# A change to a kernel

A Trainium2 kernel in raw Bass. Each change is traced through the code before it is run; then its result is given, and at the end why.

## The inputs

From the reference program:

~~~python
D_MODEL = 1024
BATCH = 1
SEQ = 256
DEPTH = 1
D_MIX = D_MODEL
ATTN_HEAD_DIM = 64
ATTN_HEADS = (D_MIX // 2) // ATTN_HEAD_DIM
ATTN_KV_HEADS = 2
ATTN_WIDTH = ATTN_HEADS * ATTN_HEAD_DIM
ATTN_KV_WIDTH = ATTN_KV_HEADS * ATTN_HEAD_DIM
WINDOW = 128
BLOCK = 128
ROPE_THETA = 10000.0
GLA_HEADS = 4
GLA_WIDTH = D_MIX - ATTN_WIDTH
GLA_DV = GLA_WIDTH // GLA_HEADS
GLA_DK = GLA_DV // 2
GLA_QK_WIDTH = GLA_HEADS * GLA_DK
GLA_GATE_RANK = 16
GLA_GATE_TAU = 16.0
GLA_CHUNK = 64
D_FF = 2816
PLE_DIM = 256
EPS = 1e-6
IN_SIZES = (ATTN_WIDTH, ATTN_KV_WIDTH, ATTN_KV_WIDTH,
            GLA_QK_WIDTH, GLA_QK_WIDTH, GLA_WIDTH, GLA_GATE_RANK, GLA_WIDTH)
D_IN = sum(IN_SIZES)
DEPTH_2 = 2
N_AB_LAYERS = (DEPTH_2 + 1) // 2
N_C_LAYERS = DEPTH_2 // 2
M_HEADS = 4
M_QK_DIM = 64
M_V_DIM = 128
M_CHUNK = 64
GATE_SOFTCAP = 15.0
G_HEADS = 4
G_K_DIM = 128
G_V_DIM = 128
G_CHUNK = 64
SHORT_CONV = 4
C_HEADS = 8
C_K_DIM = D_MODEL // C_HEADS
C_V_DIM = D_MODEL // C_HEADS
C_CHUNK = 32
def setup_inputs(seed=0):
    out = dict(first_inputs(seed))
    for name, value in second_inputs(seed + 1).items():
        if name != "x":
            out[name + "_2"] = value
    return out
def setup_inputs(seed=0):
    import zlib
    import numpy as np
    out = dict(_drawn_inputs(seed))
    spreads = {}
    factors = {'q_norm': 6.104,
     'k_norm': 5.215,
     'attn_sinks': 31.34,
     'ple_gate_norm': 3.801,
     'ffn_conv_b_2': 2.739}
    for name, (base, spread) in spreads.items():
        noise = np.random.default_rng([zlib.crc32(name.encode()), seed]).standard_normal(out[name].shape)
        drawn = base * np.exp(spread * noise) if base else spread * noise
        out[name] = __import__('jax').numpy.asarray(drawn.astype(out[name].dtype))
    for name, factor in factors.items():
        out[name] = (out[name] * factor).astype(out[name].dtype)
    return out
~~~

## The kernel

This version passes the check below. Parts that the changes do not touch are left out, as marked.

~~~python
from contextlib import ExitStack
import numpy as np
import concourse.bass as bass
from concourse import mybir
F32 = mybir.dt.float32
F32R = mybir.dt.float32r
U32 = mybir.dt.uint32
ALU = mybir.AluOpType
ACT = mybir.ActivationFunctionType
AX_X = mybir.AxisListType.X
P = 128
SEQ = 256
NT = SEQ // P
D = 1024
# ... lines 15 to 19 left out
BANK = 512
# ... lines 21 to 23 left out
EPS = 1e-6
# ... lines 25 to 27 left out
LEVELS = [64, 32, 16, 8, 4, 2, 1]
# ... lines 29 to 57 left out
    def did(self, engine, name):
        assert name not in self.made, name
        self.count[engine] = self.count.get(engine, 0) + 1
        self.made[name] = (f"{engine}_done", self.count[engine])
        return self.sem(f"{engine}_done"), 1
    def after(self, name):
        if self.numbered is None:
            return self.sem("pe_done"), 1
        s, n = self.numbered[name]
        return self.sem(s), n
def build(nc, A, out, numbered, stop=None):
    const_at, _ = shape_constants()
    ctx = ExitStack()
    with ctx:
        steps = Steps(nc, ctx, numbered)
        after = steps.after
        def sb(name, shape, dt=F32):
            return ctx.enter_context(nc.sbuf_tensor(name, shape, dt))
        def sem(name):
            return ctx.enter_context(nc.semaphore(name))
# ... lines 78 to 89 left out
        arena = sb("arena", [P, 13824])
        psum = ctx.enter_context(nc.psum_tensor("psum", [P, 8, BANK], F32))
# ... lines 92 to 94 left out
            def take(self, n, parts=P):
                a = self.tile[0:parts, self.n:self.n + n]
                self.n += n
                assert self.n <= self.tile.shape[1], self.n
                return a
        few = Columns(small)
        def bank(b, a=0, n=BANK):
            return psum[:, b, a:a + n]
        def cst(name, n=P):
            return const[:, const_at[name]:const_at[name] + n]
        ident = cst("ident")
# ... lines 106 to 114 left out
        lo_done = sem("lo_done")
        used = sem("used")
# ... lines 117 to 153 left out
        def gain_of(dve, name):
            n, value = gain_at[name]
            dve.wait_ge(gains_in[n % 2], value)
            return gain[:, n % 2, :]
# ... lines 158 to 160 left out
        FFN = SWIGLU + CONVFF
        first_slot, total_slots = {}, 0
# ... lines 163 to 204 left out
        def split_hi(act, p, shape=(4, 512), i=0):
            if p % 2 == 0:
                act.wait_ge(loaded[(p // 2) % RING], 32 * (p // 2 // RING + 1) + 32 * i)
            if not (isinstance(i, int) and p + 2 * RING * i < RING):
                act.wait_ge(used, p - RING + 1 + 2 * RING * i)
            r, hi, _ = piece_of(p, shape)
            nc.scalar.activation(hi, r, ACT.Copy).then_inc(hi_done, 1)
        def split_lo(dve, p, shape=(4, 512), i=0):
            dve.wait_ge(hi_done, p + 1 + 2 * RING * i)
            r, hi, lo = piece_of(p, shape)
            nc.vector.tensor_tensor(lo, r, hi.bitcast(F32), ALU.subtract).then_inc(lo_done, 1)
        def pool_split_lo(pool, p, shape=(4, 512)):
            pool.wait_ge(lo_done, p)
            pool.wait_ge(hi_done, p + 1)
            r, hi, lo = piece_of(p, shape)
            nc.gpsimd.tensor_tensor(lo, r, hi.bitcast(F32), ALU.subtract).then_inc(lo_done, 1)
# ... lines 221 to 227 left out
        def pe_turn(pe, X, t, b, to, tile, ready):
            pe.wait_ge(*after(ready))
            for c in range(4):
                last = nc.tensor.transpose(bank(to, c * P, P), tile[:, t, b * BANK + c * P:b * BANK + c * P + P], ident)
            last.then_inc(*steps.did("pe", f"{X}.T{t}{b}"))
# ... lines 233 to 235 left out
        def act_turn(act, X, t, b, at):
            src, hi, _ = turned(t, b, at)
            act.wait_ge(*after(f"{X}.T{t}{b}"))
            nc.scalar.activation(hi, src, ACT.Copy).then_inc(*steps.did("act", f"{X}.xh{t}{b}"))
        def dve_turn(dve, X, t, b, at):
            src, hi, lo = turned(t, b, at)
            dve.wait_ge(*after(f"{X}.xh{t}{b}"))
            nc.vector.tensor_tensor(lo, src, hi.bitcast(F32), ALU.subtract).then_inc(*steps.did("dve", f"{X}.xl{t}{b}"))
        half_power = few.take(64)
        def pool_rstd(pool, name, total, n, count, scratch):
            nc.gpsimd.tensor_scalar(scratch, total, 1.0 / count, EPS, ALU.mult, ALU.add)\
                .then_inc(*steps.did("pool", f"{name}.mean"))
            pool.wait_ge(*after(f"{name}.mean"))
            nc.gpsimd.tensor_tensor(scratch, scratch, half_power[:, 0:n], ALU.pow)\
                .then_inc(*steps.did("pool", name))
# ... lines 251 to 393 left out
        def pe_between(pe, X, piece=None):
# ... lines 395 to 409 left out
        def pe_piece(pe, p, hi, lo, start, i=0, tile=None):
            pe.wait_ge(lo_done, p + 1 + 2 * RING * i)
            wh, wl = weights(p, 1, D)
            for t, b in BANKS:
                if tile in (None, t):
                    tok, col = slice(t * P, t * P + P), slice(b * BANK, b * BANK + BANK)
# ... lines 416 to 418 left out
        def pe_last_pieces(pe, X, p, parts, start=False):
            for t, b in BANKS:
                tok, col = slice(t * P, t * P + P), slice(b * BANK, b * BANK + BANK)
# ... lines 422 to 431 left out
        def pe_out(pe, part, k, tile=None):
            if k == 0 and tile is None:
                wait_turned(pe, part, 0)
            pe_piece(pe, 2 * first_slot[part] + k, xh[:, k, :], xl[:, k, :], k == 0, tile=tile)
        def pe_out_last(pe, part):
            wait_turned(pe, part, 1)
            first = 6 if part == "ple" else 4
# ... lines 439 to 441 left out
        def pe_unit(pe, p, rows=(), columns=(), shape=(4, 512), which=(0, 1, 2, 3), tile=None):
# ... lines 443 to 457 left out
        def out_splits(split, eng, part, which):
            for k in which:
                split(eng, 2 * first_slot[part] + k, (2, D))
# ... lines 461 to 463 left out
        def pe_gate_up(pe, n, g, q, p, i):
            if not isinstance(g, int) or n * GROUPS + g >= 2:
                pe.wait_ge(hid_lo, g + n * GROUPS - 1)
            for k in range(4):
# ... lines 468 to 471 left out
                for kk in range(2):
                    kc = 2 * k + kk
                    for c in range(2):
                        for j in range(2):
                            col = slice(256 * j + 128 * c, 256 * j + 128 * c + 128)
# ... lines 477 to 508 left out
        def act_hidden(act, n, g, q, p, i):
            G0 = n * GROUPS
            first = isinstance(g, int) and g == 0
# ... lines 512 to 546 left out
        def act_hid_hi(act, n, g, q, p, i):
# ... lines 548 to 550 left out
            nc.scalar.activation(hidh[:, q], hp[:, q], ACT.Copy).then_inc(hid_hi, 1)
        def dve_hid_lo(dve, n, g, q):
            dve.wait_ge(hid_hi, g + n * GROUPS + 1)
            nc.vector.tensor_tensor(hidl[:, q], hp[:, q], hidh[:, q].bitcast(F32), ALU.subtract).then_inc(hid_lo, 1)
# ... lines 555 to 618 left out
        def rows(a):
# ... lines 620 to 623 left out
        def first_pieces(split, eng, st, which):
            for k in which if st in stages else ():
                if st in ("ple", "ab"):
                    first, shape = (2 * first_slot["emb"], (2, D)) if st == "ple" else (2 * first_slot["ab"], (8, 16))
# ... lines 628 to 631 left out
        def unit(w, *cols):
            wv = w.rearrange("(k p) n -> p k n", p=P)
            width = sum(b - a for a, b in cols)
            if len(cols) == 1:
                a, b = cols[0]
                return [((4, width), [(slice(2 * m, 2 * m + 2), wv[:, 4 * k + 2 * m:4 * k + 2 * m + 2, a:b])
                                      for m in range(2)]) for k in range(2)]
            (a, b), (c, d) = cols
            return [((4, width), [((ALL, ALL, slice(0, b - a)), wv[:, 4 * k:4 * k + 4, a:b]),
                                  ((ALL, ALL, slice(b - a, width)), wv[:, 4 * k:4 * k + 4, c:d])]) for k in range(2)]
        def wide(w):
            wv = w.rearrange("(k p) n -> p k n", p=P)
            return [[((2, D), [(slice(c, c + 1), wv[:, k + c:k + c + 1, :]) for c in range(2)])] for k in range(0, wv.shape[1], 2)]
        w_in, w_ple, ab_in, c_in = A["w_in"][0], A["ple_w_gate"][0], A["ab_w_in_2"][0], A["c_w_in_2"][0]
        PROJ = {
            "mix0": [unit(w_in, (AQ, AK)), unit(w_in, (AK, GK)), unit(w_in, (GK, GV), (GR, GO)),
                     unit(w_in, (GV, GR)), unit(w_in, (GO, GO + 512))],
            "mix0o": wide(A["w_out"][0]),
            "emb": wide(A["ple_w_proj"][0]),
            "ple": wide(w_ple),
            "abo": wide(A["ab_w_out_2"][0]),
            "hgo": wide(A["c_w_out_2"][0]),
            "ab": [[((8, 16), [((ALL, ALL, slice(8 * m, 8 * m + 8)), ab_in.rearrange("(k p) n -> p k n", p=P)[:, :, a:a + 8])
# ... lines 655 to 661 stand in the diff
            for slots in PROJ[part]:
                for shape, loads in slots:
                    sp_slot(sp, s, 0, shape, loads)
                    s += 1
        def piece_at(part, u):
            return 2 * (first_slot[part] + 2 * u)
        mix = nrm
# ... lines 669 to 676 left out
        a_ss, a_r = few.take(20), few.take(20)
        a_max, a_neg, a_den, a_exs = few.take(16), few.take(16), few.take(16), few.take(16)
        def pe_a_proj(pe):
            X = "mix0"
            pe_between(pe, X, lambda t, k: pe_unit(pe, piece_at(X, 0), rows=[(0, 512, [bank(0), bank(1)], (True, True))],
                                                   which=(k,), tile=t))
            pe_params(pe)
            pe_unit(pe, piece_at(X, 1), rows=[(0, 256, [bank(2, 0, 256), bank(3, 0, 256)], (True, True))],
                    columns=[(256, bank(4, 0, 256), True), (384, bank(4, 256, 256), False)])
            pe.wait_ge(*after("params"))
            pe_unit(pe, piece_at(X, 2), columns=[(0, bank(5, 0, 256), True), (128, bank(5, 256, 256), False)],
                    rows=[(256, 272, [bank(6, 0, 16), bank(6, 16, 16)], (True, False))], shape=(4, 272))
        def act_a_rows(act):
            act.wait_ge(used, piece_at("mix0", 2))
            sq = sqa.rearrange("p (t n) -> p t n", t=NT)
            nc.scalar.activation(sq[:, :, 0:512], psum[:, 0:2, :], ACT.Square).then_inc(*steps.did("act", "a.sq"))
            nc.scalar.activation(sq[:, :, 512:640], psum[:, 2:4, 0:128], ACT.Square).then_inc(*steps.did("act", "a.sk"))
            nc.scalar.activation(av, psum[:, 2:4, 128:256], ACT.Copy).then_inc(*steps.did("act", "a.v"))
        def pool_a(pool):
            pool.wait_ge(*after("a.ss"))
            pool_rstd(pool, "a.r", a_ss, 20, 64, a_r)
        def dve_a_sums(dve):
            sq = sqa.rearrange("p (t n) -> p t n", t=NT)
            ss = a_ss.rearrange("p (t k) -> p t k", t=NT)
            dve.wait_ge(*after("a.sk"))
            nc.vector.tensor_reduce(ss, sq.rearrange("p t (k d) -> p t k d", d=64), AX_X, ALU.add)\
                .then_inc(*steps.did("dve", "a.ss"))
        def dve_a_rows(dve):
# ... lines 705 to 721 left out
            for name, n, out_, heads in (("k", kn, kr, 2), ("q", qn, qr, 8)):
# ... lines 723 to 734 left out
                nc.vector.tensor_tensor(o[:, :, :, lo], o[:, :, :, lo], t_, ALU.subtract).then_inc(*steps.did("dve", f"a.{name}4"))
# ... lines 736 to 738 left out
                nc.vector.tensor_tensor(o[:, :, :, hi], o[:, :, :, hi], t_, ALU.add).then_inc(*steps.did("dve", f"a.{name}r"))
# ... lines 740 to 755 left out
        def act_a_turned(act):
            act.wait_ge(*after("a.T"))
            nc.scalar.activation(rows(qT), psum[:, 0:2, :], ACT.Copy).then_inc(*steps.did("act", "a.qT"))
# ... lines 759 to 831 left out
        def pe_a_out(pe):
            def products(t, groups):
                for k in range(8):
                    hd = (k % 4) * 2 + k // 4
# ... lines 836 to 864 left out
        ones = few.take(1)
# ... lines 866 to 932 left out
        def dve_level_l(dve, X, n, half, q, k, e, l, ready=()):
            blocks = lambda a: a.rearrange("p (m r) -> p m r", r=2 * half)
            left, right = slice(0, half), slice(half, 2 * half)
            for name in ready:
                dve.wait_ge(*after(name))
            dve.wait_ge(*after(f"{X}.e{n}"))
            nc.vector.tensor_tensor(blocks(l)[:, :, right], blocks(q)[:, :, right], blocks(e)[:, :, right], ALU.mult)\
                .then_inc(*steps.did("dve", f"{X}.l{n}r"))
            nc.vector.tensor_tensor(blocks(l)[:, :, left], blocks(k)[:, :, left], blocks(e)[:, :, left], ALU.mult)\
                .then_inc(*steps.did("dve", f"{X}.l{n}"))
        def act_level(act, X, n, e):
            act.wait_ge(*after(f"{X}.x{n}"))
            nc.scalar.activation(e, e, ACT.Exp).then_inc(*steps.did("act", f"{X}.e{n}"))
        ALL_LEVELS = [P] + LEVELS
# ... lines 947 to 1219 left out
        by_t = lambda a: a.rearrange("p (t n) -> p t n", t=NT)
        heads4 = lambda a: a.rearrange("p (t k d) -> p t k d", t=NT, d=P)
        ones_sq = ones.broadcast_to([P, P])
        def spread_heads(a, t=None):
            return a.rearrange("p (t k) -> p t k", k=4).unsqueeze(3).broadcast_to([P, a.shape[1] // 4, 4, P])
# ... lines 1225 to 1231 left out
        def pe_conv_unit(pe, name, ready=()):
# ... lines 1233 to 1257 left out
            def piece(t, k):
                if k == 0:
                    for m in range(2):
                        pe.wait_ge(lo_done, ab_p["small"] + m + 1)
                        wh, wl = weights(ab_p["small"] + m, 4, 16)
                        for kk in range(4):
                            kc = 4 * m + kk
                            tok = slice(t * P, t * P + P)
                            last = three(bank(7, t * 16, 16), xh[:, kc, tok], xl[:, kc, tok], wh[:, kk, :], wl[:, kk, :],
                                         start=(kc == 0 and t == 0), stop=(kc == KC - 1))
                        if t == 1:
                            last.then_inc(used, 1)
                pe_unit(pe, ab_p["mv"], rows=[(0, 512, [bank(0), bank(1)], (True, True))], which=(k,), tile=t)
# ... lines 1271 to 1476 left out
        def per_tile(pe, b, lhs, rhs, name):
            for t in range(NT):
                for x in range(4):
                    last = nc.tensor.matmul(bank(b + t, x * P, P), lhs(t, x), rhs(t, x), start=True, stop=True)
            last.then_inc(*steps.did("pe", name))
        tok_head = lambda a: lambda t, x: a[:, t * 512 + x * P:t * 512 + x * P + P]
        head_tok = lambda a: lambda t, x: a[:, x * 256 + t * P:x * 256 + t * P + P]
# ... lines 1484 to 1503 left out
        SOLVE = LEVELS[::-1][1:]
# ... lines 1505 to 1540 left out
        def dve_delta_level(dve, n):
            four = lambda a: a.rearrange("p (k n) -> p k n", k=4)
            mask = cst(f"level{SOLVE[n]}").unsqueeze(1).broadcast_to([P, 4, P])
            half = lambda a, t: a[:, t * 512:t * 512 + 512]
# ... lines 1545 to 1576 left out
        def dve_delta_prep(dve):
            four = lambda a: a.rearrange("p (k n) -> p k n", k=4)
# ... lines 1579 to 1584 left out
        def dve_delta_out(dve):
            four = lambda a: a.rearrange("p (k n) -> p k n", k=4)
# ... lines 1587 to 1659 left out
        def act_ab(act):
# ... lines 1661 to 1687 left out
            act.wait_ge(*after("m.ss"))
            nc.scalar.activation(dE, dE0, ACT.Copy).then_inc(*steps.did("act", "dE"))
            S("dg", (0, 1))
            act.wait_ge(used, ab_p["mo"] + 4)
            act.wait_ge(*after("dk.ss"))
            nc.scalar.activation(by_t(arena[:, 9216:10240]), psum[:, 6:8, :], ACT.Sigmoid).then_inc(*steps.did("act", "m.sig"))
            S("dg", (2,))
            for name, dst, b in (("kT2", kT2, 4), ("kbT", kbT, 6), ("qT2", qT2, 2)):
                act.wait_ge(*after(f"{name}.T"))
                nc.scalar.activation(rows(dst), psum[:, b:b + 2, :], ACT.Copy).then_inc(*steps.did("act", name))
# ... lines 1698 to 1700 left out
            act.wait_ge(used, ab_p["dg"] + 4)
            act.wait_ge(*after("dat"))
            nc.scalar.activation(by_t(gtmp), psum[:, 6:8, :], ACT.Silu).then_inc(*steps.did("act", "d.gate"))
# ... lines 1704 to 1708 left out
            nc.scalar.activation(by_t(d_sq), mix[:, :, 512:1024], ACT.Square).then_inc(*steps.did("act", "d.osq"))
# ... lines 1710 to 1713 left out
        def dve_ab(dve):
# ... lines 1715 to 1722 left out
            nc.vector.tensor_copy(gcum, bank(7, 0, 16)).then_inc(*steps.did("dve", "gate.col"))
# ... lines 1724 to 1739 left out
            dve.wait_ge(lo_done, ab_p["mo"] + 3)
# ... lines 1741 to 1747 left out
            nc.vector.tensor_tensor(heads4(kb), heads4(krow), spread_heads(gbeta), ALU.mult).then_inc(*steps.did("dve", "kb"))
# ... lines 1749 to 1757 left out
            dve.wait_ge(lo_done, ab_p["dg"] + 3)
# ... lines 1759 to 1762 left out
            for t in range(NT):
                dve_turn(dve, "abo", t, 1, 6 + t)
            dve.wait_ge(lo_done, 2 * first_slot["abo"] + 6)
            out_splits(split_lo, dve, "abo", (6, 7))
            first_pieces(split_lo, dve, "ffn2", (0, 1))
        def pool_ab(pool, gains):
            next_gain(pool, gains)
            pool_ab_masks(pool)
            pool_delta(pool)
            next_gain(pool, gains)
# ... lines 1773 to 2017 stand in the diff
            out_splits(split_hi, act, "hgo", (6, 7))
            first_pieces(split_hi, act, "ffn3", (0, 1))
        def dve_hg(dve):
            S = lambda n, which=(0, 1, 2, 3): splits(split_lo, dve, hu(n), which=which)
# ... lines 2022 to 2074 stand in the diff
        spread = {}
        SPREAD = [("q_norm", A["q_norm"][0]), ("k_norm", A["k_norm"][0]), ("gla_out_norm", A["gla_out_norm"][0]),
                  ("attn_sinks", A["attn_sinks"][0]), ("ab_m_gate_bias_2", A["ab_m_gate_bias_2"][0].rearrange("a b -> (a b)")),
                  ("ab_g_a_log_2", A["ab_g_a_log_2"][0]), ("ab_g_dt_bias_2", A["ab_g_dt_bias_2"][0])]
        for name, v in SPREAD:
            spread[name] = few.take(v.shape[0])
        gate_up = few.take(256, parts=16)
        p_rows = few.take(NT * 256).rearrange("p (t n) -> p t n", t=NT)
# ... lines 2083 to 2086 left out
        def pool_params(pool):
# ... lines 2088 to 2104 left out
            for dst, src in loads:
                pool.dma_start(dst, src).then_inc(params, 16)
# ... lines 2107 to 2133 left out
        def _(sp):
# ... lines 2135 to 2150 left out
        def _(pool):
# ... lines 2152 to 2177 left out
        def _(act):
            act_loads(act)
            for prev, st in steps_of:
                act_between(act, prev, st)
                first_pieces(split_hi, act, st, LATE.get(prev, ()))
# ... lines 2183 to 2188 left out
                if st == "ab":
                    act_ab(act)
                if st == "hg":
                    act_hg(act)
        @block.vector
# ... lines 2194 to 2199 stand in the diff
                if st and st.startswith("ffn"):
                    dve_ffn(dve, int(st[3]), following[st])
                if st == "mix0":
                    dve_mix0(dve)
                if st == "ple":
# ... lines 2205 to 2207 left out
                if st == "hg":
                    dve_hg(dve)
        @block.tensor
        def _(pe):
            pe.wait_ge(ident_in, 16)
            pe.wait_ge(*after("ones"))
# ... lines 2214 to 2225 left out
def kernel(**inputs):
# ... lines 2227 to 2232 left out
    def program(numbered):
        nc = _bacc.Bacc("TRN2", target_bir_lowering=False, num_devices=1)
        A = {name[3:]: nc.dram_tensor(name, a.shape, _mybir.dt.from_np(a.dtype), kind="ExternalInput").ap()
# ... lines 2236 to 2238 left out
    _, numbering = program(None)
    nc, _ = program(numbering)
    r = _run(nc, [arrays], core_ids=[0])
    return r.results[0]["out_0"]
~~~

## The check

Each version is built for the chip and then run in the instruction-level simulator with its race detector on. The run must end, and the outputs must be finite and agree with the reference within bounds. A version can fail by a data race, a semaphore race, a deadlock, NaN or inf, wrong values, a read of memory that it has not written, or a refusal by the build. The simulator fills memory that was never written with NaN and refuses most reads of bytes that still belong to an earlier tile.

## Change 1, to the kernel above

~~~diff
--- before.py
+++ after.py
@@ -655,7 +655,7 @@
                                for m, a in enumerate((MI, DA))])],
                    unit(ab_in, (MV, MO)), unit(ab_in, (MQ, MV)), unit(ab_in, (DK, DV)), unit(ab_in, (DQ, DK)),
                    unit(ab_in, (DV, DG)), unit(ab_in, (MO, MI)), unit(ab_in, (DG, DA))],
-            "hg": [unit(c_in, (n, n + 512)) for n in (1024, 1536, 0, 512, 2048, 2560, 3072, 3584)],
+            "hg": [unit(c_in, (n, n + 512)) for n in (1024, 0, 1536, 512, 2048, 3072, 3584, 2560)],
         }
         def sp_proj(sp, part):
             s = first_slot[part]
@@ -1773,245 +1773,249 @@
         HW = 4 * SEQ
         hq, hk, hb = ([arena[:, (3 * u + n) * HW:(3 * u + n + 1) * HW] for u in range(2)] for n in range(3))
         h_e = ((arena[:, 6144:7168], arena[:, 10752:11776]),
-               (arena[:, 6144:7168], arena[:, 2048:3072]))
+               (arena[:, 6144:7168], hb[0]))
         h_l = (arena[:, 7168:8192], arena[:, 8192:9216])
-        h_at, h_cross = arena[:, 9216:10240], arena[:, 10240:10752]
-        h_t1, h_t2 = (arena[:, 6144:7168], arena[:, 8192:9216]), (arena[:, 7168:8192], arena[:, 9216:10240])
-        h_sil = (arena[:, 10752:11776], arena[:, 1024:2048])
-        h_sq = arena[:, 0:1024]
-        lb_d, lb_e, log_lb, log_rest, lb_x = (few.take(8) for _ in range(5))
+        h_at, h_cross = (arena[:, 9216:10240], hq[0]), arena[:, 10240:10752]
+        h_sil = (arena[:, 10752:11776], hk[0])
+        h_sq = (hk[0], arena[:, 6144:7168])
+        lb_d, lb, rest = (few.take(8) for _ in range(3))
         h_ss, h_r = (few.take(8), few.take(8)), (few.take(8), few.take(8))
+        eps_col = few.take(1)
         wide2 = lambda b: psum[:, b:b + 2, :].rearrange("p b n -> p (b n)")
         hu = lambda n: piece_at("hg", n)
+        HF, HQ, HV, HG = (0, 2), (1, 3), (4, 7), (5, 6)
+        H_BANK = {0: 0, 1: 4, 2: 2, 3: 6, 4: 2, 5: 6, 6: 6, 7: 2}
+        LEVEL_BANK = (0, 4)
+        O_BANK = (2, 6)
+        LEVEL_ORDER = [8, 0, 1, 2, 3, 4, 5, 6, 7]
+        LEAD = 2
+        AFTER = [1, 1, 1, 2, 1, 2, 1, 1, 2, 1, 1, 1, 2, 1, 2, 2, 0, 0]
+        H_STEPS = [(u, n) for u in range(2) for n in LEVEL_ORDER]
+        def pieces_after(g):
+            first = LEAD + sum(AFTER[:g])
+            return [hu(2) + first + k for k in range(AFTER[g])] if g < len(AFTER) else []
+        def step_of(m):
+            return 9 * (m // 8) + 1 + m % 8
         def dve_bounds(dve):
             nc.vector.tensor_tensor(lb_d, lb_logits[:, 8:16], lb_logits[:, 0:8], ALU.subtract).then_inc(*steps.did("dve", "lb.d"))
-            dve.wait_ge(*after("lb.ln"))
-            nc.vector.scalar_tensor_tensor(log_rest, lb_d, 0.0, lb_e, ALU.max, ALU.add).then_inc(*steps.did("dve", "lb.1"))
-            nc.vector.scalar_tensor_tensor(log_lb, lb_d, 0.0, lb_e, ALU.min, ALU.subtract).then_inc(*steps.did("dve", "lb.a"))
-            dve.wait_ge(*after("lb.1"))
-            nc.vector.tensor_scalar(log_rest, log_rest, -1.0, None, ALU.mult).then_inc(*steps.did("dve", "lb.c"))
         def act_bounds(act):
             act.wait_ge(*after("lb.d"))
-            nc.scalar.activation(lb_e, lb_d, ACT.Abs).then_inc(*steps.did("act", "lb.abs"))
-            act.wait_ge(*after("lb.abs"))
-            nc.scalar.activation(lb_e, lb_e, ACT.Exp, scale=-1.0).then_inc(*steps.did("act", "lb.exp"))
-            act.wait_ge(*after("lb.exp"))
-            nc.scalar.activation(lb_e, lb_e, ACT.Ln, bias=1.0).then_inc(*steps.did("act", "lb.ln"))
-        def act_log1p_exp(act, name, a, src, ready):
-            for r in ready:
-                act.wait_ge(*after(r))
-            nc.scalar.activation(a, src, ACT.Abs).then_inc(*steps.did("act", f"{name}.abs"))
-            act.wait_ge(*after(f"{name}.abs"))
-            nc.scalar.activation(a, a, ACT.Exp, scale=-1.0).then_inc(*steps.did("act", f"{name}.exp"))
-            act.wait_ge(*after(f"{name}.exp"))
-            nc.scalar.activation(a, a, ACT.Ln, bias=1.0).then_inc(*steps.did("act", f"{name}.ln"))
+            nc.scalar.activation(lb, lb_d, ACT.Sigmoid).then_inc(*steps.did("act", "lb.s"))
+            nc.scalar.activation(rest, lb_d, ACT.Sigmoid, scale=-1.0).then_inc(*steps.did("act", "lb.rest"))
+        def dve_bounds_floor(dve):
+            dve.wait_ge(*after("lb.s"))
+            nc.vector.tensor_scalar(lb, lb, 1.0e-37, None, ALU.max).then_inc(*steps.did("dve", "lb.floor"))
         def act_h_forget(act, u):
-            act.wait_ge(used, hu(u) + 4)
-            act_log1p_exp(act, f"hf{u}", h_t1[u], wide2(2 * u), ())
-        def dve_h_forget(dve, u, between=None):
-            f = wide2(2 * u)
-            dve.wait_ge(*after(f"hf{u}.ln"))
-            nc.vector.scalar_tensor_tensor(h_t2[u], f, 0.0, h_t1[u], ALU.min, ALU.subtract).then_inc(*steps.did("dve", f"hf{u}.ls"))
-            dve.wait_ge(*after(f"hf{u}.ls"))
-            dve.wait_ge(*after("lb.c"))
-            dve.wait_ge(*after("lb.a"))
-            for x in range(4):
-                if between and x in (0, 2):
-                    between(x // 2)
-                t = slice(x * SEQ, x * SEQ + SEQ)
-                a, c = log_lb[:, 4 * u + x:4 * u + x + 1], log_rest[:, 4 * u + x:4 * u + x + 1]
-                nc.vector.tensor_scalar(hb[u][:, t], h_t2[u][:, t], c, a, ALU.add, ALU.max)
-                nc.vector.tensor_scalar(h_t1[u][:, t], h_t2[u][:, t], c, a, ALU.add, ALU.subtract)
-                last = nc.vector.scalar_tensor_tensor(hk[u][:, t], h_t2[u][:, t], c, f[:, t], ALU.add, ALU.subtract)
-            last.then_inc(*steps.did("dve", f"hf{u}.x"))
-        def act_h_decay(act, u, between=None):
-            act.wait_ge(*after(f"hf{u}.x"))
-            nc.scalar.activation(hk[u], hk[u], ACT.Exp).then_inc(*steps.did("act", f"hk{u}"))
-            if between:
-                between()
-            act_log1p_exp(act, f"hd{u}", h_t1[u], h_t1[u], ())
-        def dve_h_decay(dve, u):
-            dve.wait_ge(*after(f"hd{u}.ln"))
-            nc.vector.tensor_tensor(h_t1[u], h_t1[u], hb[u], ALU.add).then_inc(*steps.did("dve", f"hd{u}.lf"))
-            dve.wait_ge(*after(f"hd{u}.lf"))
+            act.wait_ge(used, hu(HF[u]) + 4)
+            f = wide2(H_BANK[HF[u]])
+            nc.scalar.activation(hb[u], f, ACT.Sigmoid).then_inc(*steps.did("act", f"hf{u}.s"))
+            nc.scalar.activation(hk[u], f, ACT.Sigmoid, scale=-1.0).then_inc(*steps.did("act", f"hf{u}.k"))
+            act.wait_ge(*after(f"hf{u}.s"))
+            act.wait_ge(*after("lb.floor"))
+            act.wait_ge(*after("lb.rest"))
             for x in range(4):
                 t = slice(x * SEQ, x * SEQ + SEQ)
-                last = nc.vector.tensor_tensor_scan(hb[u][:, t], ones.broadcast_to([P, SEQ]), h_t1[u][:, t], 0.0, ALU.mult, ALU.add)
-            last.then_inc(*steps.did("dve", f"hb{u}"))
+                col = slice(4 * u + x, 4 * u + x + 1)
+                nc.scalar.activation(hb[u][:, t], hb[u][:, t], ACT.Ln, scale=rest[:, col], bias=lb[:, col])\
+                    .then_inc(*steps.did("act", f"hf{u}.ln{x}"))
+        def dve_h_key(dve, u):
+            dve.wait_ge(*after(f"hf{u}.k"))
+            dve.wait_ge(*after("lb.rest"))
+            for x in range(4):
+                t = slice(x * SEQ, x * SEQ + SEQ)
+                last = nc.vector.tensor_scalar(hk[u][:, t], hk[u][:, t], rest[:, 4 * u + x:4 * u + x + 1], None, ALU.mult)
+            last.then_inc(*steps.did("dve", f"hk{u}"))
+        def dve_h_decay(dve, u, x):
+            dve.wait_ge(*after(f"hf{u}.ln{x}"))
+            t = slice(x * SEQ, x * SEQ + SEQ)
+            nc.vector.tensor_tensor_scan(hb[u][:, t], ones.broadcast_to([P, SEQ]), hb[u][:, t], 0.0, ALU.mult, ALU.add)\
+                .then_inc(*steps.did("dve", f"hb{u}{x}"))
         def act_h_q(act, u):
-            act.wait_ge(used, hu(2 + u) + 4)
-            nc.scalar.activation(hq[u], wide2(4 + 2 * u), ACT.Silu).then_inc(*steps.did("act", f"hq{u}"))
+            act.wait_ge(used, hu(HQ[u]) + 4)
+            nc.scalar.activation(hq[u], wide2(H_BANK[HQ[u]]), ACT.Silu).then_inc(*steps.did("act", f"hq{u}"))
         def act_h_v(act, u):
-            act.wait_ge(used, hu(4 + u) + 4)
+            act.wait_ge(used, hu(HV[u]) + 4)
             act.wait_ge(*after("hg.T11"))
-            nc.scalar.activation(mix[:, :, 512 * u:512 * u + 512], psum[:, 4 + 2 * u:6 + 2 * u, :], ACT.Copy, scale=float(P) ** -0.5)\
+            b = H_BANK[HV[u]]
+            nc.scalar.activation(mix[:, :, 512 * u:512 * u + 512], psum[:, b:b + 2, :], ACT.Copy, scale=float(P) ** -0.5)\
                 .then_inc(*steps.did("act", f"hv{u}"))
         def act_h_gate(act, u):
-            act.wait_ge(used, hu(6 + u) + 4)
-            act.wait_ge(*after("h0.P8" if u else "h0.l7"))
-            nc.scalar.activation(by_t(h_sil[u]), psum[:, 4:6, :], ACT.Silu).then_inc(*steps.did("act", f"hs{u}"))
-        def pe_h_columns(pe, n, b):
-            pe_unit(pe, hu(n), columns=[(c * P, bank(b + c // 2, (c % 2) * 256, 256), c % 2 == 0) for c in range(4)])
-        def pe_h_piece(pe, n, k, b):
-            pe_unit(pe, hu(n), rows=[(0, 512, [bank(b), bank(b + 1)], (True, True))], which=(k,))
-        def pe_h_level(pe, u, n):
+            act.wait_ge(used, hu(HG[u]) + 4)
+            act.wait_ge(*after("h0.l7"))
+            if u == 1:
+                act.wait_ge(*after("ho0.ss"))
+            b = H_BANK[HG[u]]
+            nc.scalar.activation(by_t(h_sil[u]), psum[:, b:b + 2, :], ACT.Silu).then_inc(*steps.did("act", f"hs{u}"))
+        H_FREE = {4: "hf1.k", 5: "hq1", 6: "hs0", 7: "ho0.g"}
+        def pe_h_piece(pe, p):
+            n, k = divmod(p - hu(0), 4)
+            b = H_BANK[n]
+            if k == 0 and n in H_FREE:
+                pe.wait_ge(*after(H_FREE[n]))
+            if n < 4:
+                pe_unit(pe, hu(n), columns=[(c * P, bank(b + c // 2, (c % 2) * 256, 256), c % 2 == 0) for c in range(4)], which=(k,))
+            else:
+                pe_unit(pe, hu(n), rows=[(0, 512, [bank(b), bank(b + 1)], (True, True))], which=(k,))
+        def pe_h_level(pe, g):
+            u, n = H_STEPS[g]
             X = f"h{u}"
-            if n >= 2:
-                pe.wait_ge(*after(f"{X}.put{n - 2}"))
-            elif u == 1:
-                pe.wait_ge(*after(f"h0.put{7 + n}"))
+            b = LEVEL_BANK[g % 2]
+            if g >= 2:
+                v, m = H_STEPS[g - 2]
+                pe.wait_ge(*after(f"h{v}.put{m}"))
             else:
-                pe.wait_ge(*after("hf1.x"))
+                pe.wait_ge(*after("hq0" if g else "hf0.k"))
             if n < len(ALL_LEVELS):
                 pe.wait_ge(*after(f"{X}.l{n}"))
                 l = r = h_l[n % 2]
             else:
+                pe.wait_ge(*after(f"hk{u}"))
+                pe.wait_ge(*after(f"hq{u}"))
                 l, r = hk[u], hq[u]
             if n == 0:
                 for x in range(4):
-                    last = nc.tensor.matmul(bank(0, x * P, P), head_tok(l)(0, x), head_tok(r)(1, x), start=True, stop=True)
+                    last = nc.tensor.matmul(bank(b, x * P, P), head_tok(l)(0, x), head_tok(r)(1, x), start=True, stop=True)
                 last.then_inc(*steps.did("pe", f"{X}.P{n}"))
             else:
-                per_tile(pe, 2 * (n % 2), head_tok(l), head_tok(r), f"{X}.P{n}")
-        def dve_h_put(dve, u, n):
+                per_tile(pe, b, head_tok(l), head_tok(r), f"{X}.P{n}")
+        def dve_h_put(dve, g):
+            u, n = H_STEPS[g]
             X = f"h{u}"
+            b = LEVEL_BANK[g % 2]
             dve.wait_ge(*after(f"{X}.P{n}"))
             if n == 0:
                 if u == 1:
                     dve.wait_ge(*after("h0.O"))
-                nc.vector.tensor_copy(h_cross, bank(0)).then_inc(*steps.did("dve", f"{X}.put0"))
+                nc.vector.tensor_copy(h_cross, bank(b)).then_inc(*steps.did("dve", f"{X}.put0"))
                 return
-            dve.wait_ge(*after(f"{X}.put{n - 1}" if n > 1 else f"{X}.at0"))
-            mask = cst(f"level{ALL_LEVELS[n]}") if n < len(ALL_LEVELS) else ident
-            b = 2 * (n % 2)
-            for t in range(NT):
-                four = lambda a: a.rearrange("p (m i) -> p m i", m=4)
-                last = nc.vector.copy_predicated(four(h_at[:, t * 512:t * 512 + 512]),
-                                                 mask.bitcast(U32).unsqueeze(1).broadcast_to([P, 4, P]), four(bank(b + t)))
-            last.then_inc(*steps.did("dve", f"{X}.put{n}"))
+            before = {8: f"{X}.at0", 1: f"{X}.put8"}.get(n, f"{X}.put{n - 1}")
+            dve.wait_ge(*after(before))
+            half = ALL_LEVELS[n] if n < len(ALL_LEVELS) else 0
+            if half:
+                right = lambda a: a.rearrange("p (k m r) -> p k m r", k=8, r=2 * half)[:, :, :, half:]
+                mask = cst(f"level{half}").rearrange("p (m r) -> p m r", r=2 * half)[:, :, half:]
+                mask = mask.bitcast(U32).unsqueeze(1).broadcast_to([P, 8, P // (2 * half), half])
+            else:
+                right = lambda a: a.rearrange("p (k n) -> p k n", k=8)
+                mask = ident.bitcast(U32).unsqueeze(1).broadcast_to([P, 8, P])
+            nc.vector.copy_predicated(right(h_at[u]), mask, right(wide2(b))).then_inc(*steps.did("dve", f"{X}.put{n}"))
         def dve_h_exponents(dve, m):
             u, n = divmod(m, 8)
-            ready = [f"hb{u}"] + ([f"h{(m - 2) // 8}.l{(m - 2) % 8}"] if m >= 2 else [])
+            ready = [f"hb{u}{x}" for x in range(4)] + ([f"h{(m - 2) // 8}.l{(m - 2) % 8}"] if m >= 2 else [])
             dve_level_x(dve, f"h{u}", n, ALL_LEVELS[n], hb[u], h_e[u][n % 2], ready)
-        def dve_h_levels(dve, levels, between={}):
-            for m in levels:
-                u, n = divmod(m, 8)
-                if n >= 2:
-                    dve_h_put(dve, u, n - 2)
-                    ready = [f"h{u}.P{n - 2}"]
-                else:
-                    ready = [f"h0.P{6 + n}"] if u == 1 else ["hb1"] if n == 1 else []
-                dve_level_l(dve, f"h{u}", n, ALL_LEVELS[n], hq[u], hk[u], h_e[u][n % 2], h_l[n % 2],
-                            ready + [f"hq{u}", f"hk{u}"] * (n == 0))
-                if m + 2 < 16:
-                    dve_h_exponents(dve, m + 2)
-                if m in between:
-                    between[m](dve, 0)
-                if n == 7:
-                    for last in (6, 7, 8):
-                        dve_h_put(dve, u, last)
+        def dve_h_decayed(dve, m):
+            u, n = divmod(m, 8)
+            if m >= 2:
+                v, k = divmod(m - 2, 8)
+                ready = [f"h{v}.P{k}"]
+            else:
+                ready = []
+            dve_level_l(dve, f"h{u}", n, ALL_LEVELS[n], hq[u], hk[u], h_e[u][n % 2], h_l[n % 2],
+                        ready + [f"hq{u}", f"hk{u}"] * (n == 0))
         def pe_h_out(pe, u):
             X = f"h{u}"
-            for r in (f"{X}.put8", "hv1", f"hv{u}") + (("ho0.n",) if u == 1 else ()):
+            b = O_BANK[u]
+            for r in (f"{X}.put7", f"{X}.put0", f"hv{u}") + (("hgo.xl10",) if u == 1 else ()):
                 pe.wait_ge(*after(r))
             for t in range(NT):
                 for x in range(4):
                     v = lambda s: mix[:, s, 512 * u + x * P:512 * u + x * P + P]
-                    last = nc.tensor.matmul(bank(6 + t, x * P, P), tok_head(h_at)(t, x), v(t), start=True, stop=(t == 0))
+                    last = nc.tensor.matmul(bank(b + t, x * P, P), tok_head(h_at[u])(t, x), v(t), start=True, stop=(t == 0))
                     if t == 1:
-                        last = nc.tensor.matmul(bank(7, x * P, P), h_cross[:, x * P:x * P + P], v(0), start=False, stop=True)
+                        last = nc.tensor.matmul(bank(b + 1, x * P, P), h_cross[:, x * P:x * P + P], v(0), start=False, stop=True)
             last.then_inc(*steps.did("pe", f"{X}.O"))
         def act_h_square(act, u):
             act.wait_ge(*after(f"h{u}.O"))
-            nc.scalar.activation(by_t(h_sq), psum[:, 6:8, :], ACT.Square).then_inc(*steps.did("act", f"ho{u}.sq"))
-        def pool_h(pool, u):
-            pool.wait_ge(*after(f"ho{u}.ss"))
-            pool_rstd(pool, f"ho{u}.r", h_ss[u], 8, P, h_r[u])
+            b = O_BANK[u]
+            nc.scalar.activation(by_t(h_sq[u]), psum[:, b:b + 2, :], ACT.Square).then_inc(*steps.did("act", f"ho{u}.sq"))
+        def act_h_rstd(act, u):
+            act.wait_ge(*after(f"ho{u}.ss"))
+            nc.scalar.activation(h_r[u], h_ss[u], ACT.Ln, scale=1.0 / P, bias=eps_col).then_inc(*steps.did("act", f"ho{u}.lr"))
+            act.wait_ge(*after(f"ho{u}.lr"))
+            nc.scalar.activation(h_r[u], h_r[u], ACT.Exp, scale=-0.5).then_inc(*steps.did("act", f"ho{u}.r"))
         def dve_h_sums(dve, u):
             dve.wait_ge(*after(f"ho{u}.sq"))
-            nc.vector.tensor_reduce(h_ss[u], h_sq.rearrange("p (k d) -> p k d", d=P), AX_X, ALU.add).then_inc(*steps.did("dve", f"ho{u}.ss"))
-        def dve_h_out_norm(dve, u):
-            m = mix[:, :, 512 * u:512 * u + 512]
+            nc.vector.tensor_reduce(h_ss[u], h_sq[u].rearrange("p (k d) -> p k d", d=P), AX_X, ALU.add).then_inc(*steps.did("dve", f"ho{u}.ss"))
+        def dve_h_out_gain(dve, u):
+            g = gain_of(dve, "hgh")
+            b = O_BANK[u]
+            dve.wait_ge(*after(f"ho{u}.sq"))
+            nc.vector.tensor_tensor(mix[:, :, 512 * u:512 * u + 512], psum[:, b:b + 2, :],
+                                    g[:, 512 * u:512 * u + 512].unsqueeze(1).broadcast_to([P, NT, 512]), ALU.mult)\
+                .then_inc(*steps.did("dve", "hg.last" if u else "ho0.g"))
+        def dve_h_out_gate(dve, u, t):
+            dve.wait_ge(*after("hg.last" if u else "ho0.g"))
             dve.wait_ge(*after(f"ho{u}.r"))
-            nc.vector.tensor_tensor(m.rearrange("p t (k d) -> p t k d", k=4), psum[:, 6:8, :].rearrange("p t (k d) -> p t k d", k=4),
-                                    spread_heads(h_r[u]), ALU.mult).then_inc(*steps.did("dve", f"ho{u}.n"))
-        def dve_h_out_gate(dve, u):
-            m = mix[:, :, 512 * u:512 * u + 512]
-            dve.wait_ge(*after(f"ho{u}.n"))
-            dve.wait_ge(*after("hg.last" if u else "hs0.g"))
-            nc.vector.tensor_tensor(m, m, by_t(h_sil[u]), ALU.mult).then_inc(*steps.did("dve", f"hgo.m{u}"))
+            dve.wait_ge(*after(f"hs{u}"))
+            for x in range(4):
+                m = mix[:, t, 512 * u + x * P:512 * u + x * P + P]
+                last = nc.vector.scalar_tensor_tensor(m, m, h_r[u][:, 4 * t + x:4 * t + x + 1], tok_head(h_sil[u])(t, x),
+                                                      ALU.mult, ALU.mult)
+            last.then_inc(*steps.did("dve", f"hgo.m{u}{t}"))
         def pe_hg(pe):
             pe_between(pe, "hg")
             wait_turned(pe, "hg", 1)
-            pe_h_columns(pe, 0, 0)
-            pe_h_columns(pe, 1, 2)
-            pe_h_columns(pe, 2, 4)
-            pe_h_columns(pe, 3, 6)
-            banks_read = {0: "hq0", 4: "hq1", 8: "hv0", 12: "hs0"}
-            def piece(k):
-                if k in banks_read:
-                    pe.wait_ge(*after(banks_read[k]))
-                pe_h_piece(pe, 4 + k // 4, k % 4, 6 if k // 4 == 1 else 4)
-            for k in range(3):
-                piece(k)
-            for m in range(18):
-                pe_h_level(pe, m // 9, m % 9)
-                if m == 9:
+            for p in range(hu(0), hu(2) + LEAD):
+                pe_h_piece(pe, p)
+            for g in range(len(H_STEPS)):
+                if g == 16:
+                    pe.wait_ge(*after("hs1"))
+                    for t in range(NT):
+                        pe_turn(pe, "hgo", t, 0, 6 + t, mix, f"hgo.m0{t}")
+                pe_h_level(pe, g)
+                if g == 9:
                     pe_h_out(pe, 0)
-                if m + 3 < 16:
-                    piece(m + 3)
-            pe.wait_ge(*after("hs1"))
-            for t in range(NT):
-                pe_turn(pe, "hgo", t, 0, 4 + t, mix, "hgo.m0")
+                for p in pieces_after(g):
+                    pe_h_piece(pe, p)
+            pe.wait_ge(*after("hv1"))
+            pe.wait_ge(*after("h1.put6"))
+            pe_out(pe, "hgo", 0)
             pe_h_out(pe, 1)
-            for k in range(4):
-                if k == 3:
-                    for t in range(NT):
-                        pe_turn(pe, "hgo", t, 1, 4 + t, mix, "hgo.m1")
+            for k in (1, 2):
                 pe_out(pe, "hgo", k)
+            for t in range(NT):
+                pe_turn(pe, "hgo", t, 1, 4 + t, mix, f"hgo.m1{t}")
+            pe_out(pe, "hgo", 3)
             pe_out_last(pe, "hgo")
         def act_hg(act):
             S = lambda n, which=(0, 1, 2, 3): splits(split_hi, act, hu(n), which=which)
             S(1, (0,))
             act_bounds(act)
             S(1, (1, 2, 3))
-            S(2, (0, 1))
+            S(2, (0,))
             act_h_forget(act, 0)
-            S(2, (2, 3))
-            S(3, (0,))
-            act_h_decay(act, 0)
-            S(3, (1,))
-            act_h_forget(act, 1)
-            S(3, (2, 3))
+            S(2, (1, 2, 3))
             act_h_q(act, 0)
-            split_hi(act, hu(4))
-            split_hi(act, hu(4) + 1)
-            split_hi(act, hu(4) + 2)
-            act_h_decay(act, 1, between=lambda: act_level(act, "h0", 0, h_e[0][0]))
-            split_hi(act, hu(4) + 3)
+            act_level(act, "h0", 0, h_e[0][0])
             act_level(act, "h0", 1, h_e[0][1])
-            for n in range(8):
-                split_hi(act, hu(5) + n)
-                if n > 1:
-                    act_level(act, "h0", n, h_e[0][n % 2])
-                if n == 0:
+            for m in range(16):
+                g = step_of(m)
+                for k in (g + 1, g + 2) if m == 7 else (g + 1,):
+                    for p in pieces_after(k):
+                        split_hi(act, p)
+                if m >= 14:
+                    out_splits(split_hi, act, "hgo", (2 * (m - 14), 2 * (m - 14) + 1))
+                if m + 2 < 16:
+                    u, n = divmod(m + 2, 8)
+                    act_level(act, f"h{u}", n, h_e[u][n % 2])
+                if m == 2:
+                    act_h_forget(act, 1)
+                if m == 5:
                     act_h_q(act, 1)
-                if n == 2:
+                if m == 7:
                     act_h_v(act, 0)
-                if n == 6:
-                    act_h_v(act, 1)
-            for n in range(8):
-                split_hi(act, hu(7) + n)
-                act_level(act, "h1", n, h_e[1][n % 2])
-                if n == 0:
+                if m == 8:
+                    act_h_square(act, 0)
+                if m == 9:
+                    act_h_rstd(act, 0)
                     act_h_gate(act, 0)
-                if n == 2:
-                    act_h_square(act, 0)
-                if n == 6:
+                if m == 13:
                     act_h_gate(act, 1)
-            for t in range(NT):
-                act_turn(act, "hgo", t, 0, 4 + t)
+            act_h_v(act, 1)
+            for t in range(NT):
+                act_turn(act, "hgo", t, 0, 6 + t)
             act_h_square(act, 1)
+            act_h_rstd(act, 1)
             out_splits(split_hi, act, "hgo", (4, 5))
             for t in range(NT):
                 act_turn(act, "hgo", t, 1, 4 + t)
@@ -2022,53 +2026,56 @@
             S(1, (0,))
             dve_bounds(dve)
             S(1, (1, 2, 3))
-            S(2, (0, 1))
-            dve_h_forget(dve, 0)
-            S(2, (2, 3))
-            S(3, (0,))
-            dve_h_decay(dve, 0)
-            S(3, (1,))
-            dve_h_forget(dve, 1, between=lambda m: S(3, (2 + m,)))
+            dve_bounds_floor(dve)
+            S(2, (0,))
+            dve_h_key(dve, 0)
+            for x in range(4):
+                dve_h_decay(dve, 0, x)
+            S(2, (1,))
             dve_h_exponents(dve, 0)
             dve_h_exponents(dve, 1)
-            dve_h_levels(dve, (0,))
-            dve_h_decay(dve, 1)
-            dve_h_levels(dve, range(1, 16), {10: dve_h_sums, 11: dve_h_out_norm, 15: dve_h_out_gate})
-            for t in range(NT):
-                dve_turn(dve, "hgo", t, 0, 4 + t)
+            S(2, (2, 3))
+            for m in range(16):
+                g = step_of(m)
+                for k in (g - 3, g - 2) if m == 8 else (g - 2,):
+                    if k >= 0:
+                        dve_h_put(dve, k)
+                dve_h_decayed(dve, m)
+                if m == 3:
+                    dve_h_key(dve, 1)
+                if 3 <= m < 7:
+                    dve_h_decay(dve, 1, m - 3)
+                if m + 2 < 16:
+                    dve_h_exponents(dve, m + 2)
+                for k in (g + 1, g + 2) if m == 7 else (g + 1,):
+                    for p in pieces_after(k):
+                        split_lo(dve, p)
+                if m == 9:
+                    dve_h_out_gain(dve, 0)
+                    dve_h_sums(dve, 0)
+                if m in (12, 13):
+                    dve_h_out_gate(dve, 0, m - 12)
+            out_splits(split_lo, dve, "hgo", (0,))
+            for t in range(NT):
+                dve_turn(dve, "hgo", t, 0, 6 + t)
+            dve_h_put(dve, 16)
+            dve_h_put(dve, 17)
+            out_splits(split_lo, dve, "hgo", (1,))
+            dve_h_out_gain(dve, 1)
             dve_h_sums(dve, 1)
-            dve.wait_ge(lo_done, 2 * first_slot["hgo"] + 2)
             out_splits(split_lo, dve, "hgo", (2, 3))
-            dve_h_out_norm(dve, 1)
-            dve_h_out_gate(dve, 1)
-            out_splits(split_lo, dve, "hgo", (4, 5))
+            dve_h_out_gate(dve, 1, 0)
+            dve_h_out_gate(dve, 1, 1)
+            out_splits(split_lo, dve, "hgo", (4,))
             for t in range(NT):
                 dve_turn(dve, "hgo", t, 1, 4 + t)
-            out_splits(split_lo, dve, "hgo", (6, 7))
+            out_splits(split_lo, dve, "hgo", (5, 6, 7))
             first_pieces(split_lo, dve, "ffn3", (0, 1))
         def pool_hg(pool, gains):
-            for n in range(2):
-                pool_split_lo(pool, hu(4) + n)
-            pool.wait_ge(*after("hf1.x"))
-            nc.gpsimd.memset(h_at, 0.0).then_inc(*steps.did("pool", "h0.at0"))
-            for n in range(2, 13):
-                pool_split_lo(pool, hu(4) + n)
-            g = gain_of(pool, "hgh")
-            def gate_gain(u):
-                a = by_t(h_sil[u])
-                pool.wait_ge(*after(f"hs{u}"))
-                nc.gpsimd.tensor_tensor(a, a, g[:, 512 * u:512 * u + 512].unsqueeze(1).broadcast_to([P, NT, 512]), ALU.mult)\
-                    .then_inc(*steps.did("pool", "hg.last" if u else "hs0.g"))
-            pool.wait_ge(*after("h0.O"))
-            nc.gpsimd.memset(h_at, 0.0).then_inc(*steps.did("pool", "h1.at0"))
-            pool_split_lo(pool, hu(4) + 13)
-            pool_split_lo(pool, hu(4) + 14)
-            pool_h(pool, 0)
-            gate_gain(0)
-            for n in range(15, 18):
-                pool_split_lo(pool, hu(4) + n)
-            gate_gain(1)
-            pool_h(pool, 1)
+            nc.gpsimd.memset(h_at[0], 0.0).then_inc(*steps.did("pool", "h0.at0"))
+            pool.wait_ge(*after("h0.l7"))
+            pool.wait_ge(*after("h0.P8"))
+            nc.gpsimd.memset(h_at[1], 0.0).then_inc(*steps.did("pool", "h1.at0"))
             next_gain(pool, gains)
         staged = arena[:, 4096:4096 + 5 * P].rearrange("p (b n) -> p b n", b=5)
         conv_m, conv_g, lb_logits, gate_bias = few.take(16), few.take(48), few.take(16), few.take(2)
@@ -2194,6 +2201,7 @@
         def _(dve):
             nc.vector.memset(zero_r[:, :].bitcast(F32), 0.0).then_inc(*steps.did("dve", "zero_r"))
             nc.vector.memset(ones, 1.0).then_inc(*steps.did("dve", "ones"))
+            nc.vector.memset(eps_col, EPS).then_inc(*steps.did("dve", "eps_col"))
             for prev, st in steps_of:
                 dve_between(dve, prev, st)
                 first_pieces(split_lo, dve, st, LATE.get(prev, ()))
~~~

### Trace

1. Hunks in order.
 - "hg" columns: units are now f0, q0, f1, q1, v0, g0, g1, v1.
 - Arena: `h_at` gets a second buffer in `hq[0]`, `h_e[1][1]` moves to `hb[0]`, `h_sil[1]` and `h_sq[0]` use `hk[0]`, and `h_sq[1]` uses 6144:7168.
 - Bounds, forget and decay: sigmoid and Ln on ScalarE, in-place scan on VectorE.
 - Levels: order 8,0..7, banks 0/1 and 4/5, one strided `copy_predicated`.
 - Output: rstd on ScalarE, gain on VectorE, gate per t.
 - `pe_hg`, `act_hg`, `dve_hg`: new interleave. `pool_hg`: two memsets and `next_gain`.
 - `eps_col` memset at kernel start.

2. Piece counts. `AFTER` sums to 22, plus `LEAD` 2 gives 24, which is units 2 to 7. Relative to hu(2): g0 runs piece 2; g1 3; g2 4; g3 5,6; g4 7; g5 8,9; g6 10; g7 11; g8 12,13; g9 14; g10 15; g11 16; g12 17,18; g13 19; g14 20,21; g15 22,23. Both split engines cover pieces 0..3 by `S(2, ...)`, then k=2..8 for m=0..6, k=9,10 at m=7, and k=11 up from m=8. Every piece is split once, in order. `lo_done` now comes only from VectorE here, so removing `dve.wait_ge(lo_done, ... + 2)` loses no order.

3. Does split run-ahead deadlock? `RING` is left out. The earlier ScalarE code split hu(7)+7 before level h1.7, with PE stopped after hu(7)+3 until the levels ended. It passed, so RING is at least 4. In the new code the furthest split is hgo 3 at m=15, relative piece 27, needing piece 23 used; PE does that after g15. At m=12, piece 23 needs at most 19, used after g13. At m=7, piece 15 needs 11, used after g7. A ring of 3 would stop at m=15, but is excluded.

4. Cross-engine order, first trips. g0 waits `hf0.k`, `hk0`, `hq0`. ScalarE issues `hq0` after splitting unit 2, for which PE needs only units 0 and 1. All producers precede their consumers.

5. Middle trips. ScalarE m=2 runs `act_h_forget(act, 1)` after piece 3 (g1); VectorE key at m=3, scans at m=3..6, exponents(8) at m=6 after the fourth scan. VectorE m=8 does puts 7 and 8. g9 waits `h0.put6`, then `pe_h_out` waits `h0.put7`, `h0.put0`, `hv0`; `hv0` is at ScalarE m=7 and needs piece 11 after g7. Square at m=8 follows h0.O. VectorE m=9 gives `ho0.g` and `ho0.ss`; ScalarE m=9 takes rstd, then gate 0 after piece 15 (g10). Piece 16 waits `hs0`; piece 20 waits `ho0.g`. No cycle.

6. Last trips. At g16 PE waits `hs1` (ScalarE m=13, pieces to 19 at g13) and `hgo.m00`, `hgo.m01` (VectorE m=12,13). VectorE turns before puts 16 and 17; g16 and g17 need puts 14 and 15 only. ScalarE does `hv1` after piece 23, then turns and square. `pe_out` 0 needs lo of hgo 0, already split. Splits of hgo 4,5 need at most hgo 1 used, whose lo precedes the gain step. PE turn (t,1) waits `hgo.m1{t}`; VectorE's split of 4 before it needs only hi. It ends.

7. PSUM.
 - Banks 0/1: unit 0, read by hf0, freed by `hf0.k`; then even g, each guarded by put g-2.
 - Banks 4/5: unit 1, freed by `hq0`; then odd g.
 - Banks 2/3: unit 2, freed by `hf1.k`; unit 4, by `hv0`; h0.O, read by square and then by gain after `ho0.sq`; unit 7 after `ho0.g`; freed by `hv1`.
 - Banks 6/7: unit 3, `hq1`; unit 5, `hs0`; unit 6, `hs1`; turn; h1.O after `hgo.xl10`.
 - PE waits `hv1` and `h1.put6` before `pe_out`, and h1.put7 in `pe_h_out` before the 4/5 turns. The exact `pe_out` banks are in lines left out; either half is freed if they are 0..3, as the waits suggest.
 ScalarE and VectorE never share a bank at once: gain waits for square. The Trainium skill's PSUM page makes overlapping reads an error, so that wait matters.

8. Arena aliases. `h_at[1]` over `hq[0]`: readers are levels to l7 and P8, both waited by Pool. `h_e[1][1]` over `hb[0]`: last read is x7, before l7, and exponents(9) waits `h0.l7`. `h_sq[0]` over `hk[0]`: h0.O follows P7, which followed l7. `h_sil[1]` over the same bytes waits `ho0.ss`. `h_sil[0]` at 10752 waits l7. `h_sq[1]` at 6144 follows h1.O, after l6. xh columns 0..3 are overwritten after `hgo.T`, which PE issues after piece 23. All closed.

9. First Pool memset of 9216:10240 now has no wait. The removed `hf1.x` wait protected `h_t2[1]`, at those bytes, which is gone. Whether an earlier stage's readers are ordered before it rests on Pool's preceding work, in lines left out. A residual risk, not a finding.

10. Values. Old `log_lb` is logsigmoid(d) and `log_rest` logsigmoid(-d). New Ln(rest·sigmoid(f)+lb) equals the old logaddexp, and rest·sigmoid(-f) equals the old key. `lb` is floored at 1e-37 before Ln, so no log of zero. The scan in place reads each element before writing it. ScalarE's own read-after-write has waits `hf{u}.s` and `lb.rest`; VectorE's gate waits for gain. `h_r` column 4t+x matches the (t, head) order of the sums.

11. Put shapes. For half=64 the views are [P,8,1,64]; for half=1, [P,8,64,1]; at most three free dims, like the `[P,t,4,P]` operands elsewhere. Only right-half columns are copied: the free axis is the query, and `dve_level_l` puts q in the right half, so left columns carry no masked-in scores. The memset covers the rest. put8 first, then put1 waits `put8`.

12. Columns with `which=(k,)`: the body of `pe_unit` is left out; rows already use it that way. `eps_col` is written before any `ho.ss` that ScalarE waits for. `hg.last` moves to the VectorE gain read, the last reader of the gain; the wait inside `next_gain` is left out. `few` shrinks by 15 columns.

13. Weighing: no printed line gives a cycle, collision or wrong value. The riskiest new access is the Pool write over `hq[0]`, closed by `pool.wait_ge(*after("h0.l7"))` and the P8 wait. Left over are the unguarded first memset (race) and the unseen `pe_unit` and `next_gain`. A pass is the likelier result.

Verdict before the run: it passes the check (chance of passing: 79 in 100).

### Result

The version passed the check. It also gave the right result on a Trainium2 chip.

## Why change 1 passed

A near version failed with a data race:

~~~text
PsumBankConflict: PSUM bank conflict (core 0): Activation READ(psum) and the earlier DVE READ(psum) both use PSUM bank 6, partitions 0-31, and nothing orders them: the earlier instruction is DVE instruction #905 and engine Activation is only synchronized with DVE instructions through #903.
Prior Instruction I-4733 : DVE TensorTensor wait:S[pe_done]>=155 out=[dt.float32@arena_set+12288:[[13824, 128], [1024, 2], [1, 512]]] in=[dt.float32@psum_set+3072:[[4096, 128], [1, 1024]], dt.float32@gain_set+1536:[[2048, 128], [0, 2], [1, 512]]] op=AluOpType.mult  update:S[dve_done]++1
[cut]
~~~

From that version to this one:

~~~diff
--- before.py
+++ after.py
@@ -1847,14 +1847,10 @@
             b = H_BANK[HG[u]]
             nc.scalar.activation(by_t(h_sil[u]), psum[:, b:b + 2, :], ACT.Silu).then_inc(*steps.did("act", f"hs{u}"))
-        H_FREE = {4: "hf1.k", 5: "hq1", 6: "hs0", 7: "ho0.read"}
+        H_FREE = {4: "hf1.k", 5: "hq1", 6: "hs0", 7: "ho0.g"}
         def pe_h_piece(pe, p):
             n, k = divmod(p - hu(0), 4)
             b = H_BANK[n]
             if k == 0 and n in H_FREE:
-                if n == 7:
-                    pe.wait_ge(*after("ho0.g"))
-                    pe.wait_ge(*after("ho0.sq"))
-                else:
-                    pe.wait_ge(*after(H_FREE[n]))
+                pe.wait_ge(*after(H_FREE[n]))
             if n < 4:
                 pe_unit(pe, hu(n), columns=[(c * P, bank(b + c // 2, (c % 2) * 256, 256), c % 2 == 0) for c in range(4)], which=(k,))
@@ -1944,5 +1940,5 @@
             g = gain_of(dve, "hgh")
             b = O_BANK[u]
-            dve.wait_ge(*after(f"h{u}.O"))
+            dve.wait_ge(*after(f"ho{u}.sq"))
             nc.vector.tensor_tensor(mix[:, :, 512 * u:512 * u + 512], psum[:, b:b + 2, :],
                                     g[:, 512 * u:512 * u + 512].unsqueeze(1).broadcast_to([P, NT, 512]), ALU.mult)\
~~~

The break point was `dve_h_out_gain`. It reads `psum[:, b:b + 2, :]` on VectorE while `act_h_square` reads the same banks on ScalarE. Here `dve.wait_ge(*after(f"ho{u}.sq"))` makes the square complete first.

The near version waited only for `h{u}.O`, the event on which the square also waits, so both reads became ready together. Its message shows this. DVE #905 waits `pe_done>=155`, reads `psum` at 3072 = 6 × 512, which is bank 6, and `gain` at 1536 = 1024 + 512. That is the u = 1 gain, with `O_BANK[1] = 6`. The message does not name the Activation instruction. `act_h_square(act, 1)` is the ScalarE read of that bank which waits only for `h1.O`.

The u = 0 pair in bank 2 had the same direct wait, but the printed order already ordered it: at m=9 VectorE's `split_lo` before the gain waits for `hi_done` of pieces that ScalarE splits after the square of m=8. For u = 1 no such split stands between, since the high parts of hgo 0 and 1 are split at m=14, before the square.

`H_FREE[7] = "ho0.g"` now suffices for unit 7, because `ho0.g` cannot fire before `ho0.sq`. The near version listed both waits.

The deciding rule comes from the message and from the Trainium skill's PSUM page: two engines may not access one bank and quadrant at once, read against read included. The page measured that pair as an error with wrong data on trn2. The near version on a chip: not run.

The trace in hindsight. The forecast was right. Step 7 decided it: "gain waits for square", with the remark that overlapping reads are an error. One statement in step 1 is false: `h_e[1][1]` does not move to `hb[0]`. It was `arena[:, 2048:3072]`, which is `hb[0]` already, so only its spelling changed; likewise `h_sil[1]` was at `hk[0]` before. The order checks of step 8 still hold.

Recounted: `AFTER` sums to 22; pieces run to relative 23; RING of at least 4 follows from the old `hu(7)+7` split against PE's `hu(7)+3`; the bounds and `eps_col` take 25 columns of `few` where the bounds took 40, 15 fewer.

Step 13 named the Pool memset over `hq[0]` as riskiest, whereas the near run broke at the PSUM read pair that step 7 closed.

Steps 3, 7, 9 and 12 leaned on left-out lines. The pass settles, for the checker, the unguarded first memset, the `pe_out` banks, `pe_unit` with `which=(k,)`, and `next_gain`.

To carry over. When a change makes VectorE read a PSUM result that ScalarE also reads, check that one read waits for the other and not only for the matmul, and that the bank's next writer waits for whichever read comes last.
